# A change to a kernel

A Trainium2 kernel in raw Bass. Each change is traced through the code before it is run; then its result is given, and at the end why.

## The inputs

From the reference program:

~~~python
D_MODEL = 1024
BATCH = 1
SEQ = 128
DEPTH = 2
DEC_BATCH = 1
DEC_SEQ = 256
PAST_LEN = 128
GRID_W = 64
C_CONV = 256
CONV_W = 31
C_FNO = 256
FNO_GROUPS = 4
FNO_GW = C_FNO // FNO_GROUPS
N_HEADS = 8
HEAD_DIM = 64
C_RWKV = N_HEADS * HEAD_DIM
G_RANK = 128
W_RANK = 64
A_RANK = 64
N_DIR = 2
N_BRANCH = 3
D_FF = 2816
N_EXPERTS = 8
TOP_K = 2
D_FF_E = 1408
N_DENSE = (DEPTH + 1) // 2
N_MOE = DEPTH // 2
RMS_EPS = 1e-6
LN_EPS = 1e-5
GN_EPS = 64e-5
OFF_CONV = 0
OFF_FNO = OFF_CONV + 2 * C_CONV
OFF_RWKV = OFF_FNO + C_FNO
N_SHIFT = 3 * C_RWKV + G_RANK + N_DIR * (W_RANK + A_RANK)
OFF_GATE = OFF_RWKV + N_SHIFT
D_IN = OFF_GATE + N_BRANCH * D_MODEL
kernel_name = "hybrid_conv_fnet_rwkv7_diffusion_step"
~~~

The reference program's inputs, by name, type and shape:

~~~text
x_prompt: float32 [1, 128, 1024]
x_sample: float32 [1, 256, 1024]
state_rwkv: float32 [1, 2, 2, 8, 64, 64]
c: float32 [1, 1024]
c_ctx: float32 [1024]
norm1: float32 [2, 1024]
norm2: float32 [2, 1024]
w_ada: float32 [2, 1024, 6144]
b_ada: float32 [2, 6144]
w_in: float32 [2, 1024, 5760]
dw_w: float32 [2, 31, 256]
dw_b: float32 [2, 256]
conv_ln_g: float32 [2, 256]
conv_ln_b: float32 [2, 256]
w_conv_out: float32 [2, 256, 1024]
w_fno_out: float32 [2, 256, 1024]
shift_mu: float32 [2, 1920]
g_up: float32 [2, 128, 512]
dec_w0: float32 [2, 2, 512]
dec_up: float32 [2, 2, 64, 512]
iclr_a0: float32 [2, 2, 512]
iclr_up: float32 [2, 2, 64, 512]
k_k: float32 [2, 512]
k_a: float32 [2, 512]
r_k: float32 [2, 8, 64]
gn_g: float32 [2, 512]
gn_b: float32 [2, 512]
w_rwkv_out: float32 [2, 512, 1024]
w_o: float32 [2, 1024, 1024]
ffn_w_gate: float32 [1, 1024, 2816]
ffn_w_up: float32 [1, 1024, 2816]
ffn_w_down: float32 [1, 2816, 1024]
w_router: float32 [1, 1024, 8]
b_router: float32 [1, 8]
moe_w_gate: float32 [1, 8, 1024, 1408]
moe_w_up: float32 [1, 8, 1024, 1408]
moe_w_down: float32 [1, 8, 1408, 1024]
final_norm: float32 [1024]
~~~

## The kernel

This version passes the check below. Parts that the changes do not touch are left out, as marked.

~~~python
from contextlib import ExitStack
import numpy as np
import concourse.bass as bass
from concourse import mybir
P = 128
DM, DEPTH = 1024, 2
TP, TS = 128, 256
T = TP + TS
SEG = ((0, TP), (TP, T))
KD = DM // P
GRID, CONV_W = 64, 31
CC, CF, CR = 256, 256, 512
# ... lines 13 to 18 left out
LEVELS = 5
NZ = 15
OFF_Z, OFF_G = 768, 2688
DFF, KF = 2816, 22
BRANCHES = (1, 0, 2)
# ... lines 24 to 30 stand in the diff
E_PIECES += [("moe_w_down", k, 1, 0, DM) for k in range(KE - 1)]
E_PIECES += [("moe_w_down", KE - 1, 1, h * DM // 2, DM // 2) for h in range(2)]
NPC = len(E_PIECES)
E_RAW, E_PARTS = NPC // 2, 4
E_AHEAD = E_PARTS - 1
# ... lines 36 to 41 stand in the diff
FILL = 4
F32R = mybir.dt.float32r
I32 = mybir.dt.int32
U32 = mybir.dt.uint32
ALU = mybir.AluOpType
ACT = mybir.ActivationFunctionType
AX = mybir.AxisListType
def tables():
    i = np.arange(P)
    out = {}
    out["ident"] = np.eye(P)
    out["ones"] = np.ones((P, P))
# ... lines 54 to 59 stand in the diff
    c = np.arange(HD)
    ang = 2 * np.pi * (np.outer(c, c) % HD) / HD
    for name, m in (("dft_c", np.cos(ang)), ("dft_s", np.sin(ang))):
        out[name] = np.kron(np.eye(2), m)
    for name, n in (("p", TP), ("s", TS)):
        t = np.arange(n)
        ang = 2 * np.pi * (np.outer(t, t) % n) / n
        scale = 1.0 / np.sqrt(n * HD)
        both = np.stack([np.cos(ang), -np.sin(ang)]) * scale
        out["time_" + name] = both.reshape(2, n // P, P, n).transpose(2, 1, 0, 3).reshape(P, -1)
    s, t = np.arange(C)[:, None], np.arange(C)[None, :]
    both = []
    for strict in (s < t, s > t):
        incl = strict | (s == t)
        both.append(np.concatenate([strict, incl, strict, incl], 1))
    out["pair_mask"] = np.tile(np.concatenate(both, 1), (2, 1))
    lev = []
    for m in range(LEVELS):
        b = 1 << m
        low = (s // (2 * b) == t // (2 * b)) & (s // b > t // b)
        lev += [low, low.T]
    out["level_mask"] = np.tile(np.concatenate(lev, 1), (2, 1))
# ... lines 82 to 88 stand in the diff
        at[k] = (n, v.shape[1])
        n += v.shape[1]
    return at, n
VEC = {
    "A": (("dw_w", 62), ("dw_b", 2), ("conv_ln_g", 2), ("conv_ln_b", 2), ("norm1", 8), ("norm2", 8)),
# ... lines 94 to 97 left out
R_CW, R_RK, R_CNT, R_SL, R_FL, R_PS, R_JL, R_TM = 180, 252, 276, 284, 356, 372, 388, 408
# ... lines 99 to 115 left out
def e_transposes(pe, s, transpose, psum, eprod, i, c):
# ... lines 117 to 120 left out
    for k in range(kn):
        last = transpose(psum[6 + c % 2][:, k * P:(k + 1) * P], eprod[:, (k0 + k) * P:(k0 + k + 1) * P])
# ... lines 123 to 129 left out
def e_rest(eng, s, e_raw, e_w, i, n):
    _, _, kn, _, w = E_PIECES[n % NPC]
    eng.wait_ge(s("e_rounded"), i * NPC + n + 1)
    wr, wl = (p[:, 0:kn * w] for p in e_w[n % E_PARTS])
    eng.tensor_tensor(wl, e_raw[n % E_RAW][:, 0:kn * w], wr.bitcast(F32), ALU.subtract).then_inc(s("e_rest"), 1)
def build(nc, dram, outs, marks):
    yp, ys, new_state = outs
    tcol, ncols = table_columns()
    with ExitStack() as ctx:
# ... lines 139 to 141 left out
        psum = [ctx.enter_context(nc.psum_tensor(f"bank{i}", [P, 512], F32)) for i in range(8)]
        used = {}
        def cut(name, start, n):
            used[name] = (start, start + n)
            assert start + n <= TOTAL, (name, start + n)
            return nc.alloc_sbuf_tensor_at(name, [P, n], F32, offset=base + 4 * start, align_bytes=4)[:, :]
        def parts(name, w, k, *starts):
            return [nc.alloc_sbuf_tensor_at(f"{name}_{part}", [P, k * w], F32R, offset=base + 4 * start, align_bytes=4)[:, :]
                    .rearrange("p (k t) -> p k t", k=k) for part, start in zip(("rounded", "rest"), starts)]
# ... lines 151 to 153 left out
        first = cut("first", o, n_first); o += n_first
# ... lines 155 to 193 left out
        agn1 = cut("agn1", used["BK"][0], NM * T)
# ... lines 195 to 197 left out
        xin = cut("xin", o, 3 * DM).rearrange("p (j d) -> p j d", j=3)
# ... lines 199 to 209 left out
        ada_at = {(l, g): cut(f"ada{l}_{g}", o + 512 * (g - 1) if g else used["adas"][0], 512)
# ... lines 211 to 218 left out
        assert ffn_at + (KF + 6) * T <= used["tok"][0] and used["kk"][1] - used["z"][0] >= KF * T
        ROUTER = TOTAL - 64 - NE
        assert o <= ROUTER, o
        wrt = cut("wrt", ROUTER, 64).rearrange("p (k e) -> p k e", k=KD)
        brt = cut("brt", ROUTER + 64, NE)
        at_ = lambda name: used[name][0]
        merged = [cut(f"merged{k}", at_("Tt") + (4 + k) * T if k < 4 else at_("kk") + (k - 4) * T, T) for k in range(KD)]
        h_parts = {
            "z": parts("h1", T, KD, at_("AR"), at_("BK")),
            "gate": parts("hg", T, KD, at_("AR"), at_("tok")),
            "ffn": parts("h2", T, KD, at_("tok"), at_("vtok")),
            "merged": parts("merged", T, KD, at_("z"), at_("z") + KD * T),
            "prod": parts("prod", T, KF, at_("z"), ffn_at),
        }
        assert at_("z") + 2 * KD * T <= used["cvT"][1]
        NSLOT = 3
        w_parts = [parts(f"weights{i}", P, 4, at_("St") + 1024 * i, at_("St") + 1024 * i + 512) for i in range(NSLOT)]
        branch_parts = [parts("fnp", T, 2, at_("low"), used["cq"][1]), parts("cvp", T, 2, at_("hT"), at_("hT") + 2 * T),
                        parts("yp", T, NM, at_("hT") + 4 * T, at_("Y"))]
        ring_r = [parts(f"ring{i}", 2 * SLOT // 4, 2, at_(f"ring{i}"))[0].rearrange("p a b -> p (a b)") for i in range(RING)]
# ... lines 239 to 253 stand in the diff
        rt_i = rt[:, 560:600].bitcast(I32)
# ... lines 255 to 261 stand in the diff
        BELOW_NORM = min(n for n in range(E_RAW) if used[f"e_raw{n}"][1] > used["sq"][0])
        assert used["e_raw0"][0] >= used["z"][0] + 2 * KD * T
        def tab(name):
            a, n = tcol[name]
            return first[:, a:a + n] if name in FIRST else second[:, a - n_first:a - n_first + n]
        ident, ones, heads, before, iota = (tab(k) for k in ("ident", "ones", "heads", "before", "iota"))
        pair_mask = tab("pair_mask").rearrange("p (d w) -> p d w", d=2)
        level_mask = tab("level_mask").rearrange("p (l w) -> p l w", l=2 * LEVELS)
        time_p = tab("time_p").rearrange("p (j k n) -> p j k n", j=1, k=2)
        time_s = tab("time_s").rearrange("p (j k n) -> p j k n", j=2, k=2)
        eps = {v: tab("eps")[:, i:i + 1] for i, v in enumerate((1e-6, 1e-5, 64e-5))}
# ... lines 273 to 276 left out
                for name, n in VEC[g]:
                    vat[name, l] = (2 * l + gi, r)
                    r += n
        def v(name, l, i=0, n=1):
            g, r = vat[name, l]
# ... lines 282 to 287 stand in the diff
                self.h, self.n = ctx.enter_context(nc.semaphore(name)), 0
        def sem(name):
            if name not in sems:
                sems[name] = Sem(name)
            return sems[name]
        def at(name, *key):
            return sem(name).h, marks.get((name,) + key, 1)
        class Counts:
            def __init__(self, steps):
                self.steps = steps
            def up(self, name, *key, by=1):
                s = sem(name)
                s.n += by
                marks[(name,) + key] = s.n
                if by == 1:
                    self.last = (s.h, s.n)
                return s.h, by
            def step(self):
                return self.up(self.steps)
            def read(self, *job):
                name = f"bank_free{marks.get(('bank',) + job, 0)}"
                self.last = at(name, *job)
                return sem(name).h, 1
# ... lines 311 to 318 left out
        def drained(*job):
            return at(f"bank_free{marks.get(('bank',) + job, 0)}", *job)
# ... lines 321 to 323 left out
        def add(key, src, last):
            blocks.append((key, src, last))
        def halves(key, w, c0, n, last):
            for half in range(2):
                add(key + (half,), cols(w, c0, n, 4 * half), last)
        def add_ada(l, chunks):
            for i in chunks:
                for half in range(2):
                    for j in range(2):
                        add(("ada", l, i, half, j), cols(dram["w_ada"][l], 512 * i + 256 * j, 256, 4 * half), ("ada", l, i, half))
        add_ada(0, range(4))
        for l in range(DEPTH):
# ... lines 336 to 342 left out
            for b in BRANCHES:
                w, k = (("w_conv_out", 2), ("w_fno_out", 2), ("w_rwkv_out", 4))[b]
                for i in range(4):
                    add(("bw", l, b, i, 0), cols(dram[w][l], 256 * i, 256, 0, k), ("br", l, b, 2 * i + 1))
                    halves(("gate", l, b, i), dram["w_in"][l], OFF_G + DM * b + 256 * i, 256, ("gate", l, b, 2 * i + 1))
# ... lines 348 to 395 left out
        def _(sp):
            S = Counts("sync_step")
            for n, (key, (src, k, w), last) in enumerate(blocks):
                if key[0] == "z" and key[2:] == (4, 0):
# ... lines 400 to 402 left out
                    for i, src_ in enumerate((dram["dec_up"][l].rearrange("d r c -> (d r) c"),
                                              dram["iclr_up"][l].rearrange("d r c -> (d r) c"), dram["g_up"][l])):
                        sp.dma_start(low[:, i, :], src_).then_inc(*S.up("low_in", l, by=16))
# ... lines 406 to 414 left out
                sp.dma_start(dst, src).then_inc(*S.up(f"block_in{n % RING}", *key, by=16))
            sp.wait_ge(*at("x_parts", "merged", DEPTH - 1, 3))
            def expert_weights(e, job):
                for n, (name, k0, kn, c0, w) in enumerate(E_PIECES):
                    if job is None and n == BELOW_NORM:
                        sp.wait_ge(*at("h2_ready", DEPTH - 1))
                    if n >= E_RAW and job is None:
                        sp.wait_ge(sem("e_rest").h, n - E_RAW + 1)
                    elif n >= E_RAW:
                        sp.wait_ge(sem("e_rest").h, job * NPC + n - E_RAW + 1)
                    elif job is not None:
                        sp.wait_ge(sem("e_rest").h, (job - 1) * NPC + n - E_RAW + NPC + 1)
                    src = dram[name][0, e].rearrange("(k p) n -> p k n", p=P)[:, k0:k0 + kn, c0:c0 + w]
                    dst = e_raw[n % E_RAW][:, 0:kn * w].rearrange("p (k n) -> p k n", k=kn)
                    sp.dma_start(dst, src).then_inc(sem(e_landed(n)).h, 16)
            expert_weights(0, None)
            sp.wait_ge(*at("jobs_ready"))
# ... lines 432 to 435 left out
            for n in range(E_AHEAD):
                sp.sem_inc(sem(e_landed(n)).h, 16)
            sp.wait_ge(sem("out_stored").h, 16 * 7)
        @block.tensor
        def _(pe):
# ... lines 441 to 456 left out
            def transpose(out, src, n=P):
                return pe.transpose(out, src, ident[0:n, 0:n])
            def mm(out, lhsT, rhs, start, stop):
                return pe.matmul(out, lhsT, rhs, start=start, stop=stop)
# ... lines 461 to 555 left out
            for l in range(DEPTH):
# ... lines 557 to 609 left out
                for m in range(NM):
# ... lines 611 to 614 left out
                    mm(b[:, 0:T], tab("spread")[g, :], ksq[g, 0, :], True, True).then_inc(*E.fill("kkn", l, m))
# ... lines 616 to 863 left out
            s = lambda name: sem(name).h
            pe.sem_inc(s("e_used"), 2)
# ... lines 866 to 870 left out
            def turn_tokens(ks):
                for k in ks:
                    b = begin("htok", k, use=HTOK_BANK[k])
# ... lines 874 to 876 left out
                    last.then_inc(*E.fill("htok", k))
            def h2_pair(g):
                return sem("h2_ready").h, marks.get(("h_even", DEPTH - 1, 1, g), 1)
# ... lines 880 to 886 left out
            for g in range(4):
                pe.wait_ge(*at("h_odd", DEPTH - 1, 1, g))
                pe.wait_ge(*h2_pair(g))
                for k in (2 * g, 2 * g + 1):
                    last = mm(logit[0:NE, 0:T], wrt[:, k, :], hT[:, k, :], k == 0, k == KD - 1)
            last.then_inc(*E.fill("logit"))
            pe.sem_inc(s("e_used"), E_PARTS - 2)
            turn_tokens(range(1))
            b = begin("logit_turned", use=2)
            for j in range(3):
                last = pe.transpose(b[:, j * NE:(j + 1) * NE], lgT[0:NE, j * P:(j + 1) * P], ident[0:NE, 0:NE])
# ... lines 898 to 903 left out
            ch = rt[:, 0:24]
            mm(b[:, 0:24], before, ch, True, False)
            mm(b[:, 8:24], ones, ch[:, 0:16], False, False)
            mm(b[:, 16:24], ones, ch[:, 0:8], False, False)
            for i in range(3):
                last = mm(b[:, 24:32], ones, ch[:, i * NE:(i + 1) * NE], False, i == 2)
# ... lines 910 to 912 left out
            def e_piece(i, n, x, k_out):
                _, k0, kn, _, w = E_PIECES[n]
                pe.wait_ge(s("e_rest"), i * NPC + n + 1)
                wr, wl = e_w[n % E_PARTS]
                for k in range(kn):
                    for c0 in range(0, w, 512):
                        cols_ = slice(k * w + c0, k * w + min(w, c0 + 512))
# ... lines 920 to 924 left out
                last.then_inc(s("e_used"), 1)
            def gather(h, part):
                for j in range(3):
                    last = mm(psum[2 + h][:, :], sel[:, j, :], hT_parts[part][:, j, h * 512:(h + 1) * 512],
# ... lines 929 to 946 stand in the diff
                    pe.wait_ge(s("e_ey"), i * 2 + 2)
                if n_ >= 2:
                    pe.wait_ge(s("e_sc_done"), i * 6 + n_ - 1)
                cols_ = slice(half * 512, (half + 1) * 512)
# ... lines 951 to 954 left out
            pe.wait_ge(s("e_sel"), 1)
            for h in range(2):
                gather(h, 0)
            for k in range(6):
# ... lines 959 to 965 stand in the diff
                pe.wait_ge(s("e_hG"), i * 2 + 2)
                for c in range(3):
                    pe.wait_ge(s("e_prod"), i * 3 + 3 + (1 if c == 2 else 0))
                    if c == 2:
                        slots(i)
                    for n in range(c * CHUNK_PIECES, (c + 1) * CHUNK_PIECES):
                        which = int(E_PIECES[n][0] == "moe_w_up")
# ... lines 973 to 978 stand in the diff
                        e_transposes(pe, s, transpose, psum, eprod, i, c - 1)
                for n in range(3 * CHUNK_PIECES, NPC):
# ... lines 981 to 999 stand in the diff
                    for k in range(4):
                        gate_col = mods[:, DEPTH - 1, 40 + 4 * half + k, t:t + 1].broadcast_to([P, P])
                        last = mm(psum[2 * t + half][:, k * P:(k + 1) * P], gate_col, ident, True, True)
            last.then_inc(*E.up("gate_rows"))
            for n_ in range(6):
                scatter(njobs, n_)
        @block.scalar
        def _(act):
            E = Counts("act_step")
            a = act.activation
            for i, name in enumerate(("c_ctx", "c")):
                act.dma_start(crow[8 * i:8 * i + 8, :], flat(dram[name]).rearrange("(r c) -> r c", c=P))\
                    .then_inc(*E.up("crow_in", by=16))
            act.dma_start(first, dram["tables"][:, 0:n_first]).then_inc(*E.up("first_in", by=16))
            for j in range(3):
                src = dram["x_prompt"][0] if j == 0 else dram["x_sample"][0][(j - 1) * P:j * P, :]
                act.dma_start(xin[:, j, :], src).then_inc(*E.up("x_in", by=16))
            def rows_in(l):
                for g in (2 * l, 2 * l + 1):
                    r = 0
                    for name, n in VEC["AB"[g % 2]]:
                        act.dma_start(rows[r:r + n, g, :], flat(dram[name][l]).rearrange("(r c) -> r c", c=P))\
                            .then_inc(*E.up(f"rows_in{l}", by=16))
                        r += n
            def load_state(l):
                sti = st_in.rearrange("p (h k) -> p h k", h=NH)
                for d in range(2):
                    act.dma_start(sti[64 * d:64 * d + 64, :, :], dram["state_rwkv"][0, l, d].rearrange("h v k -> v h k"))\
                        .then_inc(*E.up("st_in", l, by=16))
            def vectors(l):
                act.wait_ge(*filled("vec", l))
                for g in (2 * l, 2 * l + 1):
                    n = sum(r for _, r in VEC["AB"[g % 2]])
                    ins = a(vec[:, g, 0:n], bank("vec", l)[:, g * P:g * P + n], ACT.Copy)
# ... lines 1034 to 1040 left out
            for k in range(KD):
                act.wait_ge(*filled("xt", k))
                a(xT[:, k, :], bank("xt", k)[:, 0:T], ACT.Copy).then_inc(*E.read("xt", k))
            def ada_copies(l, groups):
                for g in groups:
                    act.wait_ge(*at("block_used", "ada", l, 4 * g + 3, 1))
                    a(ada_at[l, g], psum[4 + g][:, :], ACT.Copy).then_inc(*E.up("ada_copied", l, g))
# ... lines 1048 to 1067 left out
            def convert(n):
# ... lines 1069 to 1076 left out
                a(w_parts[n % NSLOT][0], raw, ACT.Copy).then_inc(*E.up("rounded_ready", *key))
# ... lines 1078 to 1089 left out
            def rounded(phase, l, g, src):
                a(h_parts[phase][0][:, 2 * g:2 * g + 2, :], src, ACT.Copy).then_inc(*E.up("x_rounded", phase, l, g))
            s = lambda name: sem(name).h
            def e_round(i, n0, n1):
                for n in range(n0, n1):
                    _, _, kn, _, w = E_PIECES[n % NPC]
                    act.wait_ge(s("e_used"), i * NPC + n + 1)
                    if n % NPC < E_AHEAD:
                        act.wait_ge(s(e_landed(n % NPC)), i * 16 + 16 * (n // NPC + 1))
                    elif n % E_RAW < E_AHEAD:
                        act.wait_ge(s(e_landed(n)), i * 16 + 16)
                    else:
                        act.wait_ge(s(e_landed(n)), i * (16 * NPC // E_RAW) + 16 * (n // E_RAW + 1))
                    a(e_w[n % E_PARTS][0][:, 0:kn * w], e_raw[n % E_RAW][:, 0:kn * w], ACT.Copy).then_inc(s("e_rounded"), 1)
# ... lines 1104 to 1119 left out
            for l in range(DEPTH):
                squares(l)
                if l == 0:
# ... lines 1123 to 1131 left out
                    act.dma_start(second, dram["tables"][:, n_first:ncols]).then_inc(*E.up("second_in", by=16))
                    act.dma_start(wrt, dram["w_router"][0].rearrange("(k p) e -> p k e", p=P)).then_inc(*E.up("router_in", by=16))
                    act.dma_start(brt, dram["b_router"].broadcast_to([P, NE])).then_inc(*E.up("router_in", by=16))
# ... lines 1135 to 1140 left out
                for m in range(NZ):
                    ahead("z", l, m)
                    act.wait_ge(*filled("z", l, m))
                    a(z[:, m, :], bank("z", l, m)[:, 0:T], ACT.Copy).then_inc(*E.read("z", l, m))
# ... lines 1145 to 1206 left out
                for m in range(2):
                    act.wait_ge(*filled("fno2", l, m))
                    a(fnT[:, m, :], bank("fno2", l, m)[:, 0:T], ACT.Copy).then_inc(*E.read("fno2", l, m))
                exps(0)
                for d in range(2):
                    if d == 1:
                        ada_copies(l, (1, 2))
                    for cp in range(NCP):
                        for i in range(3 if d == 0 else 2):
                            act.wait_ge(*filled("tok", l, d, cp, i))
                            dst = tok[:, i, cp, :] if i < 2 else vtok[:, cp, :]
                            a(dst, bank("tok", l, d, cp, i)[:, :], ACT.Copy).then_inc(*E.read("tok", l, d, cp, i))
# ... lines 1219 to 1224 left out
                    for lev in range(1, LEVELS + 1):
                        for u in range(NCP):
# ... lines 1227 to 1230 left out
                            a(Xs[n % 2], bank("X", l, d, lev, u)[:, :], ACT.Copy).then_inc(*E.read("X", l, d, lev, u))
# ... lines 1232 to 1234 left out
                    for i, step in enumerate(steps(d)):
# ... lines 1236 to 1239 left out
                        a(Wb[i % 2][q, :], bank("W", l, d, i)[q, :], ACT.Copy).then_inc(*E.read("W", l, d, i))
# ... lines 1241 to 1243 left out
                    if d == 0:
                        low_sigmoids(1, 0, range(2, NM))
                        low_sigmoids(1, 1, range(NM))
                        for cp in range(NCP):
# ... lines 1248 to 1250 left out
                            a(Y[:, cp, :], bank("Y", l, d, cp)[:, :], ACT.Copy).then_inc(*E.read("Y", l, d, cp))
# ... lines 1252 to 1256 left out
                    a(so, bank("sf", l, d)[0:64, :], ACT.Copy).then_inc(*E.read("sf", l, d))
                    act.wait_ge(*E.latest())
                    act.dma_start(new_state[0, l, d].rearrange("h v k -> v h k"), so.rearrange("p (h k) -> p h k", h=NH))\
                        .then_inc(*E.up("out_stored", "state", l, d, by=16))
                def branch_rounded(pos, src, g=0):
                    a(branch_parts[pos][0][:, 2 * g:2 * g + 2, :], src, ACT.Copy).then_inc(*E.up("branch_rounded", l, pos, g))
                def branch_convert(pos, m):
# ... lines 1264 to 1268 left out
                    a(high, raw, ACT.Copy).then_inc(*E.up("branch_high", l, pos, m))
# ... lines 1270 to 1276 left out
                for i in range(3 * KD):
# ... lines 1278 to 1317 left out
                    if b_ == 2 and m > 0:
                        act.wait_ge(*at("gated", l, 2, m - 1))
                        a(h_parts["merged"][0][:, m - 1, :], merged[m - 1], ACT.Copy).then_inc(*E.up("m_rounded", l, m - 1))
                act.wait_ge(*at("gated", l, 2, KD - 1))
                a(h_parts["merged"][0][:, KD - 1, :], merged[KD - 1], ACT.Copy).then_inc(*E.up("m_rounded", l, KD - 1))
# ... lines 1323 to 1335 left out
                if l == DEPTH - 1:
                    e_round(0, 0, 1)
                root(l, 1)
                if l == DEPTH - 1:
                    a(stat[:, 95:96], eps[1e-6], ACT.Sigmoid)
                    e_round(0, 1, 2)
                act.wait_ge(*at("modA_ready", l, 1))
                modulate(l, 1)
                if l % 2 == 0:
                    for m in range(KF + 1):
# ... lines 1346 to 1352 left out
                        if m > 0:
                            act.wait_ge(*drained("fu", l, m - 1))
                            a(h_parts["prod"][0][:, m - 1, :], fprod[(m - 1) % 3], ACT.Copy)\
# ... lines 1356 to 1361 left out
            for j in range(2):
                for half in range(2):
                    a(xtok[:, j, half * 512:(half + 1) * 512], bank("xtok", j, half)[:, :], ACT.Copy)\
                        .then_inc(*E.read("xtok", j, half))
            def round_tokens(ks):
                for k in ks:
                    act.wait_ge(*filled("htok", k))
                    flatk = hT_parts[0].rearrange("p j d -> p (j d)")[:, k * 512:(k + 1) * 512]
                    a(flatk, bank("htok", k)[:, :], ACT.Copy).then_inc(*E.up("htok_rounded", k))
            act.wait_ge(*at("out_stored", "state", DEPTH - 1, 1))
            e_round(0, 2, E_AHEAD)
            round_tokens(range(2))
            act.wait_ge(*at("chosen_ready"))
            for i in range(2):
# ... lines 1376 to 1391 stand in the diff
            act.wait_ge(*at("jobs_ready"))
            njobs = act.value_load(rt_i[0:1, 0:1], min_val=NE, max_val=NJOB)
            with act.Fori(0, njobs) as i:
                def e_turn(c):
                    act.wait_ge(s("e_pT_full"), i * 3 + c + 1)
                    src, dst, _ = e_turned(psum, eprodT, c)
                    a(dst, src, ACT.Copy).then_inc(s("e_pT"), 1)
                done = E_AHEAD
                for c, (c0, n) in enumerate(CHUNKS):
                    e_round(i, done, CHUNK_PIECES * (c + 1) + E_PARTS - 1)
                    done = CHUNK_PIECES * (c + 1) + E_PARTS - 1
                    act.wait_ge(s("e_used"), i * NPC + E_PARTS + CHUNK_PIECES * (c + 1))
                    act.wait_ge(s("e_prod"), i * 3 + 3 + c)
                    a(esig[:, 0:n], psum[2 * (c % 2)][:, 0:n], ACT.Sigmoid).then_inc(s("e_sig"), 1)
# ... lines 1406 to 1419 stand in the diff
                for half in range(2):
                    a(ey[0][:, half * 512:(half + 1) * 512], psum[4 + half][:, :], ACT.Copy, scale=wslot).then_inc(s("e_eyr"), 1)
            root_table()
            for j in range(3):
                act.wait_ge(*at("y_sum", j))
                a(htok[:, j, :], yacc[:, j, :], ACT.Square, accum_out=stat[:, 84 + j:85 + j]).then_inc(*E.up("y_squared", j))
                act.wait_ge(*at("y_squared", j))
                a(stat[:, 88 + j:89 + j], stat[:, 84 + j:85 + j], ACT.Sqrt, bias=eps[1e-6], scale=1.0 / DM)\
                    .then_inc(*E.up("y_root", j))
            for j in range(3):
                act.wait_ge(*at("y_ready", j))
                dst = yp[0] if j == 0 else ys[0][(j - 1) * P:j * P, :]
                act.dma_start(dst, yacc[:, j, :]).then_inc(*E.up("out_stored", "y", j, by=16))
        @block.vector
        def _(dve):
            E = Counts("dve_step")
            tt, ts, stt = dve.tensor_tensor, dve.tensor_scalar, dve.scalar_tensor_tensor
            M, A, SUB = ALU.mult, ALU.add, ALU.subtract
# ... lines 1438 to 1446 left out
            def normed(l, which, meanwhile=None):
# ... lines 1448 to 1454 left out
                for g in range(4):
# ... lines 1456 to 1465 left out
                    elif g == 2 and (which == 0 or l % 2 == 0):
                        rest("ffn" if which else "z", l, 1, hT[:, 2:4, :])
            def residual(job, l, gate, which):
                for m in range(KD):
# ... lines 1470 to 1478 left out
                    if job(m)[0] == "fdown":
                        if m < 4:
                            ins.then_inc(sem(f"bank_free{m}").h, 1)
# ... lines 1482 to 1513 left out
            for l in range(DEPTH):
# ... lines 1515 to 1584 left out
                def prep(d):
# ... lines 1586 to 1588 left out
                    for m in range(NM):
                        o_ = slice(m * T, (m + 1) * T)
                        dve.tensor_tensor_scan(tmp4[2][:, o_], tab("reset"), sg[:, o_], 0.0, M, A).then_inc(*E.step())
# ... lines 1592 to 1619 left out
                def later_decay():
                    for m in range(NM):
                        dve.wait_ge(*drained('low', l, 1, 0, m))
                        o_ = slice(m * T, (m + 1) * T)
                        dve.tensor_tensor_scan(cum1[:, o_], tab("reset"), dec1[:, o_], 0.0, M, A).then_inc(*E.step())
# ... lines 1625 to 1839 left out
            def group(a_, n, inner=NE):
                return rt[:, a_:a_ + n * inner].rearrange("p (j e) -> p j e", e=inner)
            lg = rt[:, R_LG:R_LG + 24]
            dve.wait_ge(*filled("logit"))
            dve.tensor_copy(lgT[0:NE, :], bank("logit")[0:NE, 0:T]).then_inc(*E.read("logit"))
            dve.wait_ge(*filled("logit_turned"))
            tt(group(R_LG, 3), bank("logit_turned")[:, 0:24].rearrange("p (j e) -> p j e", e=NE),
               brt.rearrange("p (j e) -> p j e", j=1).broadcast_to([P, 3, NE]), A).then_inc(*E.read("logit_turned"))
            dve.wait_ge(*E.latest())
            for j in range(3):
                dve.max(rt[:, R_MX + 8 * j:R_MX + 8 * j + 8], lg[:, 8 * j:8 * j + 8]).then_inc(*E.step())
            dve.wait_ge(*E.latest())
            mx = group(R_MX, 3)
            tt(rt[:, R_D:R_D + 3], mx[:, :, 0], mx[:, :, 1], SUB).then_inc(*E.step())
            for j in range(3):
                dve.max_index(rt[:, R_IX + 8 * j:R_IX + 8 * j + 8].bitcast(U32), rt[:, R_MX + 8 * j:R_MX + 8 * j + 8],
                                     lg[:, 8 * j:8 * j + 8]).then_inc(*E.step())
            dve.wait_ge(*E.latest())
            dve.tensor_copy(rt[:, R_IF:R_IF + 24], rt[:, R_IX:R_IX + 24].bitcast(U32)).then_inc(*E.step())
            dve.wait_ge(*E.latest())
            code8 = tab("code")[:, 0:NE]
            for i in range(2):
                tt(group(R_OH + 24 * i, 3), code8.rearrange("p (j e) -> p j e", j=1).broadcast_to([P, 3, NE]),
                   group(R_IF, 3)[:, :, i:i + 1].broadcast_to([P, 3, NE]), ALU.is_equal).then_inc(*E.step())
            dve.wait_ge(*E.latest())
            tt(rt[:, 0:24], rt[:, R_OH:R_OH + 24], rt[:, R_OH + 24:R_OH + 48], A).then_inc(*E.up("chosen_ready"))
            def token_rests(ks):
                for k in ks:
                    dve.wait_ge(*at("htok_rounded", k))
                    hi, lo = (p_.rearrange("p j d -> p (j d)")[:, k * 512:(k + 1) * 512] for p_ in hT_parts)
                    tt(lo, bank("htok", k)[:, :], hi.bitcast(F32), SUB).then_inc(*E.read("htok", k))
            token_rests(range(1))
            dve.wait_ge(*filled("rank"))
            rk = rt[:, R_RK:R_RK + 24]
            stt(rk, bank("rank")[:, 0:24], 1.0, rt[:, 0:24], A, M).then_inc(*E.step())
            cnt = rt[:, R_CNT:R_CNT + 8]
            dve.tensor_copy(cnt, bank("rank")[:, 24:32]).then_inc(*E.read("rank"))
            dve.wait_ge(*E.latest())
            by_slot = lambda a_: rt[:, a_:a_ + 72].rearrange("p (j t e) -> p j t e", j=3, t=3)
            for t in range(3):
                ts(by_slot(R_SL)[:, :, t, :], group(R_RK, 3), -1.0 - P * t, None, A).then_inc(*E.step())
            s = lambda name: sem(name).h
            def select_slots(code):
                for j in range(3):
                    ins = ts(sel[:, j, :], iota, rt[:, code(R_SL + 24 * j)], None, ALU.is_equal)
# ... lines 1885 to 1891 stand in the diff
            token_rests(range(1, 6))
            fl = rt[:, R_FL:R_FL + 16]
            for t in range(2):
                ts(fl[:, 8 * t:8 * t + 8], cnt, float(P * (t + 1)), None, ALU.is_gt).then_inc(*E.step())
            dve.wait_ge(*E.latest())
            dve.tensor_tensor_scan(rt[:, R_PS:R_PS + 16], ones[:, 0:16], fl, 0.0, M, A).then_inc(*E.step())
            dve.wait_ge(*E.latest())
            tt(rt[:, R_PS:R_PS + 16], rt[:, R_PS:R_PS + 16], fl, M).then_inc(*E.step())
            jl = rt[:, R_JL:R_JL + 17]
            dve.wait_ge(*E.latest())
            dve.tensor_reduce(jl[:, 0:1], rt[:, R_PS:R_PS + 16], AX.X, ALU.max).then_inc(*E.step())
            dve.wait_ge(*E.latest())
            ts(jl[:, 0:1], jl[:, 0:1], float(NE), None, A).then_inc(*E.step())
            dve.tensor_copy(jl[:, 1:9], code8).then_inc(*E.step())
            extra = group(R_TM, 8, 16)
            tt(extra, rt[:, R_PS:R_PS + 16].rearrange("p (q i) -> p q i", q=1).broadcast_to([P, 8, 16]),
               tab("code")[:, 1:9].rearrange("p (q i) -> p q i", i=1).broadcast_to([P, 8, 16]), ALU.is_equal).then_inc(*E.step())
            dve.wait_ge(*E.latest())
            tt(extra, extra, tab("code")[:, 8:24].rearrange("p (q i) -> p q i", q=1).broadcast_to([P, 8, 16]), M).then_inc(*E.step())
# ... lines 1911 to 1913 left out
            t1 = rt[:, R_TM:R_TM + 17]
            ts(t1, jl, float(NE), -float(NE), ALU.is_ge, M).then_inc(*E.step())
            ts(rt[:, R_TM + 32:R_TM + 49], jl, float(2 * NE), -float(NE), ALU.is_ge, M).then_inc(*E.step())
            dve.wait_ge(*E.latest())
            tt(t1, t1, rt[:, R_TM + 32:R_TM + 49], A).then_inc(*E.step())
# ... lines 1919 to 1921 left out
            dve.tensor_copy(rt_i[:, 1:17], t1[:, 1:17]).then_inc(*E.step())
            dve.tensor_copy(rt_i[:, 0:1], jl[:, 0:1]).then_inc(*E.step())
            dve.tensor_copy(rt_i[:, 17:34], jl).then_inc(*E.up("jobs_ready"))
            dve.wait_ge(*at("zeroed", "yacc"))
            dve.wait_ge(*at("zeroed", "wslot"))
            dve.wait_ge(*at("jobs_ready"))
            dve.sem_inc(s("e_prod"), 3)
            dve.sem_inc(s("e_eyr"), 2)
            njobs = dve.value_load(rt_i[0:1, 0:1], min_val=NE, max_val=NJOB)
# ... lines 1931 to 1940 left out
            def output_rest(i):
                for half in range(2):
                    dve.wait_ge(s("e_eyr"), i * 2 + half + 1)
                    cols_ = slice(half * 512, (half + 1) * 512)
                    stt(ey[1][:, cols_], psum[4 + half][:, :], wslot, ey[0][:, cols_].bitcast(F32), M, SUB).then_inc(s("e_ey"), 1)
            def e_rests(i, n0, n1):
                for n in range(n0, n1):
                    e_rest(dve, s, e_raw, e_w, i, n)
            for i in range(2):
                dve.wait_ge(*at("weights_ready", i))
            for i in range(2):
                oh = group(R_OH + 24 * i, 3)
                tt(oh, oh, group(R_P + 3 * i, 3, 1).broadcast_to([P, 3, NE]), M).then_inc(*E.step())
            dve.wait_ge(*E.latest())
            first_, second_ = (rt[:, R_OH + 24 * i:R_OH + 24 * i + 24].rearrange("p (j t e) -> p j t e", j=3, t=1)
# ... lines 1956 to 1965 stand in the diff
                    src, rounded_, dst = e_turned(psum, eprodT, c)
                    tt(dst, src, rounded_.bitcast(F32), SUB).then_inc(s("e_pT_rest"), 1)
                done = E_AHEAD
                output_rest(i)
                for c, (c0, n) in enumerate(CHUNKS):
                    for n_ in range(3 * c, 3 * c + 3 if c < 2 else 6):
# ... lines 1972 to 1977 stand in the diff
                    tt(esig[:, 0:n], esig[:, 0:n], psum[2 * (c % 2)][:, 0:n], M).then_inc(s("e_silu"), 1)
                    dve.wait_ge(s("e_silu"), i * 3 + c + 1)
# ... lines 1980 to 1990 stand in the diff
                hG_rest(i + 1)
                e_rests(i, GATHERED_AT + E_PARTS, NPC + E_AHEAD)
            output_rest(njobs)
            dve.wait_ge(*at("gate_rows"))
            dve.wait_ge(*at("fin_row_in"))
            dve.wait_ge(*drained("xtok", 2, 1))
            def scaled(j):
                for half in range(2):
                    add_output(njobs, 2 * j + half)
                for half in range(2):
                    y = yacc[:, j, half * 512:(half + 1) * 512]
                    dve.wait_ge(s("e_sc_done"), njobs * 6 + 2 * j + half + 1)
# ... lines 2003 to 2017 left out
        def _(pool):
            E = Counts("pool_step")
            def rests(*kinds, first=0, count=None):
                for n in phase_pieces(*kinds)[first:count]:
# ... lines 2022 to 2025 left out
            def add_square(l, which, k, m):
# ... lines 2027 to 2030 left out
                pool.tensor_tensor(sq[:, k, :], sq[:, k, :], sq[:, m, :], ALU.add).then_inc(*E.up("sq_added", l, which, k))
# ... lines 2032 to 2038 left out
            for l in range(DEPTH):
# ... lines 2040 to 2044 left out
                rests(("z", l), ("cf", l), first=NSLOT)
                pool.wait_ge(*filled("cf", l, 5))
                pool.memset(St, 0.0).then_inc(*E.up("St_zero", l))
                for d in range(2):
                    pool.wait_ge(*filled("pair", l, d, NCP - 1, NH // 2 - 1))
                    for u in range(NCP):
                        pool.tensor_copy(Tt[:, u, :, :], tab("eye64").rearrange("p (a w) -> p a w", a=1).broadcast_to([P, NH, C]))\
# ... lines 2052 to 2058 left out
                for i in range(3 * KD):
                    rests(("gate", l), first=max(2 * i + 2, NSLOT), count=2 * i + 4)
# ... lines 2061 to 2065 left out
                rests(("o", l), first=10, count=13)
                add_square(l, 1, 2, 3)
                rests(("o", l), first=13)
# ... lines 2069 to 2071 left out
                if l % 2 == 0:
                    rests(("fg", l), ("fu", l), ("fd", l), count=NSLOT)
                    x_rests("ffn", l)
                    rests(("fg", l), ("fu", l), ("fd", l), first=NSLOT)
            pool.wait_ge(*filled("o", DEPTH - 1, KD - 1))
            for zero in (ey[0], ey[1], selT):
                pool.memset(zero.bitcast(F32), 0.0).then_inc(*E.step())
            pool.memset(wslot, 0.0).then_inc(*E.up("zeroed", "wslot"))
            e_rest(pool, lambda name: sem(name).h, e_raw, e_w, 0, 0)
# ... lines 2081 to 2086 stand in the diff
        "ffn_w_gate", "ffn_w_up", "ffn_w_down", "w_router", "b_router",
        "moe_w_gate", "moe_w_up", "moe_w_down", "final_norm"]
_OUTS = [(1, TP, DM), (1, TS, DM), (1, DEPTH, 2, NH, HD, HD)]
def kernel(**inputs):
    import concourse.bacc as bacc
    from concourse.bass_utils import run_bass_kernel_spmd as run
    arrays = {n: np.ascontiguousarray(inputs[n]) for n in _INS}
    arrays["tables"] = np.concatenate(list(tables().values()), 1)
    marks = {}
    for _ in range(2):
        nc = bacc.Bacc("TRN2", target_bir_lowering=False, num_devices=1)
        dram = {n: nc.dram_tensor(f"in_{n}", a.shape, F32, kind="ExternalInput").ap() for n, a in arrays.items()}
        outs = [nc.dram_tensor(f"out_{i}", s, F32, kind="ExternalOutput").ap() for i, s in enumerate(_OUTS)]
# ... lines 2100 to 2102 left out
~~~

## The check

Each version is built for the chip and then run in the instruction-level simulator with its race detector on. The run must end, and the outputs must be finite and agree with the reference within bounds. A version can fail by a data race, a semaphore race, a deadlock, NaN or inf, wrong values, a read of memory that it has not written, or a refusal by the build. The simulator fills memory that was never written with NaN and refuses most reads of bytes that still belong to an earlier tile.

## Change 1, to the kernel above

~~~diff
--- before.py
+++ after.py
@@ -24,7 +24,7 @@
 NE, DE, KE = 8, 1408, 11
 CHUNKS = ((0, 512), (512, 512), (1024, 384))
 DOWN = ((0, 4), (4, 4), (8, 3))
-GATHER_AT, GATHERED_AT = 29, 31
+SELECT_AT, SLOTS_AT, ROWS_AT, GATHERED_AT = 20, 20, 27, 31
 HTOK_BANK = (0, 1, 4, 5, 6, 7)
 SCATTER_AT = (3, 5, 7, 9, 11, 13)
 E_PIECES = [(which, 2 * k, 2, c0, n) for c0, n in CHUNKS for which in ("moe_w_gate", "moe_w_up") for k in range(KD // 2)]
@@ -36,6 +36,7 @@
 assert NPC % E_RAW == 0 and NPC % E_PARTS == 0
 CHUNK_PIECES = KD
 NCODE = 3 * NE
+E_RAW_AT = 25640
 NJOB = 16
 DECAY = float(np.exp(-0.5))
 F32 = mybir.dt.float32
@@ -54,6 +55,7 @@
     out["before"] = (i[:, None] < i[None, :]) * 1.0
     out["iota"] = np.tile(np.arange(P), (P, 1))
     out["code"] = np.tile(np.arange(24), (P, 1))
+    out["token"] = i[:, None] + P * np.arange(4)[None, :]
     out["eps"] = np.tile(np.array([1e-6, 1e-5, 64e-5, 0.0]), (P, 1))
     out["heads"] = (i[:, None] // HD == i[None, :] // HD) * 1.0
     out["spread"] = (i[:, None] % 32 == 16 * (i[None, :] // HD)) * 1.0
@@ -82,7 +84,7 @@
     out["eye64"] = np.tile(np.eye(C), (2, 1))
     out["reset"] = np.tile(np.arange(T) % C != 0, (P, 1))
     return {k: np.asarray(v, np.float32) for k, v in out.items()}
-FIRST = ("ident", "ones", "before", "iota", "code", "eps")
+FIRST = ("ident", "ones", "before", "iota", "code", "token", "eps")
 def table_columns():
     at, n = {}, 0
     for k, v in tables().items():
@@ -239,15 +241,18 @@
         wide = [parts(f"wide{i}", P, 4, at_("hT") + 512 * i)[0] for i in range(3)]
         o = low_end
         htok = cut("htok", o, 3 * DM).rearrange("p (j d) -> p j d", j=3)
-        hT_parts = parts("htoken", DM, 3, o, o + 3 * DM); o += 6 * DM
+        hT_parts = parts("htoken", DM, 3, o, o + 3 * DM)
+        hgt = cut("hgt", o, DM); o += 6 * DM
         hG = parts("hG", P, KD, o, o + DM); o += 2 * DM
         eprod = cut("eprod", o, DE); o += DE
-        hgt = cut("hgt", used["eprod"][0], DM)
         ey = [p_[:, 0, :] for p_ in parts("ey", DM, 1, o, o + DM)]; o += 2 * DM
         eprodT = parts("eprodT", P, KE, o, o + DE); o += 2 * DE
         sel, selT = parts("sel", P, 3, o, o + 3 * P); o += 6 * P
-        wsel = cut("wsel", o, 3); o += 3
+        wsel = cut("wsel", o, 6).rearrange("p (j w) -> p j w", w=2); o += 6
         wslot = cut("wslot", o, 1); o += 1
+        wnext = cut("wnext", o, 1); o += 1
+        rows_at = cut("rows_at", o, 1).bitcast(I32); o += 1
+        spare = cut("spare", o, 1); o += 1
         esig = cut("esig", o, 512); o += 512
         lgT = cut("lgT", used["esig"][0], T)
         rt = cut("rt", o, 900); o += 900
@@ -255,7 +260,8 @@
         yacc = cut("yacc", used["hT"][0], 3 * DM).rearrange("p (j d) -> p j d", j=3)
         xtok = cut("xtok", used["xT"][0], 3 * DM).rearrange("p (j d) -> p j d", j=3)
         fin_row = cut("fin_row", o, DM); o += DM
-        o = (o + 7) // 8 * 8
+        assert o <= E_RAW_AT
+        o = E_RAW_AT
         e_raw = [cut(f"e_raw{i}", o + i * DM, DM) for i in range(E_RAW)]; o += E_RAW * DM
         e_w = [[p[:, 0, :] for p in parts(f"e_w{i}", DM, 1, o + 2 * i * DM, o + (2 * i + 1) * DM)] for i in range(E_PARTS)]
         assert o + 2 * E_PARTS * DM <= ROUTER
@@ -282,6 +288,7 @@
             return vec[:, g, r + i:r + i + n]
         def gsig(i):
             return tmp4[3 if i % 8 >= 4 else 0][:, (i % 4) * T:(i % 4 + 1) * T]
+        h_rows = nc.dram_tensor("h_rows", [T, DM], F32, kind="Internal").ap()
         sems = {}
         class Sem:
             def __init__(self, name):
@@ -929,18 +936,22 @@
                               part + j == 0, part == 1 and j == 2)
                 if part == 1:
                     last.then_inc(s("e_gather"), 1)
-            def turn_gathered(i):
+            def turn_gathered(first):
                 for h in range(2):
-                    pe.wait_ge(s("e_hgt"), i * 2 + h + 1)
+                    if first:
+                        pe.wait_ge(s("e_hgt"), h + 1)
                     for k in range(4):
                         last = transpose(psum[h][:, k * P:(k + 1) * P], hgt[:, (4 * h + k) * P:(4 * h + k + 1) * P])
                     last.then_inc(s("e_hT_full"), 1)
             def slots(i):
                 for j in range(3):
-                    transpose(psum[4][:, j * P:(j + 1) * P], sel[:, j, :].bitcast(F32))
+                    last = transpose(psum[4][:, j * P:(j + 1) * P], sel[:, j, :].bitcast(F32))
+                last.then_inc(s("e_selT_full"), 1)
+            def slot_rows(i):
+                pe.wait_ge(s("e_wsel"), i + 1)
                 for j in range(3):
-                    last = mm(psum[5][:, 0:1], sel[:, j, :].bitcast(F32), wsel[:, j:j + 1], j == 0, j == 2)
-                last.then_inc(s("e_selT_full"), 1)
+                    last = mm(psum[5][:, 0:2], sel[:, j, :].bitcast(F32), wsel[:, j, :], j == 0, j == 2)
+                last.then_inc(s("e_slot_full"), 1)
             def scatter(i, n_):
                 j, half = divmod(n_, 2)
                 if n_ == 0:
@@ -959,7 +970,8 @@
                 pe.wait_ge(*drained("htok", k))
             for h in range(2):
                 gather(h, 1)
-            turn_gathered(0)
+            turn_gathered(True)
+            slot_rows(0)
             pe.wait_ge(*at("jobs_ready"))
             njobs = pe.value_load(rt_i[0:1, 0:1], min_val=NE, max_val=NJOB)
             with pe.Fori(0, njobs) as i:
@@ -973,6 +985,8 @@
                         e_piece(i, n, hG, lambda k, c0: (psum[2 * (c % 2) + which], k == 0, k == KD - 1))
                         if n in SCATTER_AT:
                             scatter(i, SCATTER_AT.index(n))
+                        if n == SLOTS_AT:
+                            slot_rows(i + 1)
                     if c == 1:
                         pe.wait_ge(s("e_sc_done"), i * 6 + 6)
                     if c > 0:
@@ -981,19 +995,16 @@
                     k0 = E_PIECES[n][1]
                     if k0 == 0:
                         pe.wait_ge(s("e_selT"), i * 2 + 2)
+                        pe.wait_ge(s("e_rows_at"), i + 2)
                     if k0 == DOWN[1][0]:
                         e_transposes(pe, s, transpose, psum, eprod, i, 2)
                     for c in range(3):
                         if k0 == DOWN[c][0]:
                             pe.wait_ge(s("e_pT_rest"), i * 3 + c + 1)
                     e_piece(i, n, eprodT, lambda k, c0: (psum[4 + (E_PIECES[n][3] + c0) // 512], k == 0, k == KE - 1))
-                    if n == GATHER_AT:
-                        pe.wait_ge(s("e_sel"), i + 2)
-                        for h in range(2):
-                            for part in range(2):
-                                gather(h, part)
-                    elif n == GATHERED_AT:
-                        turn_gathered(i + 1)
+                    if n == GATHERED_AT:
+                        pe.wait_ge(s("e_rows_in"), i * 16 + 16)
+                        turn_gathered(False)
             pe.wait_ge(s("e_hG"), njobs * 2 + 2)
             for t in range(2):
                 for half in range(2):
@@ -1376,16 +1387,16 @@
                 a(rt[:, R_P + 3 * i:R_P + 3 * i + 3], rt[:, R_D:R_D + 3], ACT.Sigmoid, scale=1.0 if i == 0 else -1.0)\
                     .then_inc(*E.up("weights_ready", i))
             round_tokens(range(2, 6))
-            def e_gathered(i):
+            def e_gathered():
                 for h in range(2):
-                    act.wait_ge(s("e_gather"), i * 2 + h + 1)
+                    act.wait_ge(s("e_gather"), h + 1)
                     a(hgt[:, h * 512:(h + 1) * 512], psum[2 + h][:, :], ACT.Copy).then_inc(s("e_hgt"), 1)
             def e_hG_round(i):
                 for h in range(2):
                     act.wait_ge(s("e_hT_full"), i * 2 + h + 1)
                     a(hG[0][:, 4 * h:4 * h + 4, :], psum[h][:, :].rearrange("p (k s) -> p k s", k=4), ACT.Copy)\
                         .then_inc(s("e_hG_rounded"), 1)
-            e_gathered(0)
+            e_gathered()
             act.dma_start(fin_row, dram["final_norm"].rearrange("(o d) -> o d", o=1).broadcast_to([P, DM]))\
                 .then_inc(*E.up("fin_row_in", by=16))
             e_hG_round(0)
@@ -1406,14 +1417,13 @@
                     if c == 1:
                         act.wait_ge(s("e_selT_full"), i + 1)
                         a(selT, psum[4][:, 0:3 * P].rearrange("p (j s) -> p j s", j=3), ACT.Copy).then_inc(s("e_selT"), 1)
-                        a(wslot, psum[5][:, 0:1], ACT.Copy).then_inc(s("e_selT"), 1)
+                        act.wait_ge(s("e_rows_at"), i + 1)
+                        a(wslot, wnext, ACT.Copy).then_inc(s("e_selT"), 1)
                     if c > 0:
                         e_turn(c - 1)
                 e_round(i, done, done + 4)
                 e_turn(2)
-                e_round(i, done + 4, GATHER_AT + E_PARTS)
-                e_gathered(i + 1)
-                e_round(i, GATHER_AT + E_PARTS, GATHERED_AT + E_PARTS)
+                e_round(i, done + 4, GATHERED_AT + E_PARTS)
                 e_hG_round(i + 1)
                 e_round(i, GATHERED_AT + E_PARTS, NPC + E_AHEAD)
                 act.wait_ge(s("e_used"), i * NPC + E_PARTS + NPC)
@@ -1885,7 +1895,7 @@
                 return ins
             def select_weights(code):
                 for j in range(3):
-                    ins = dve.tensor_copy(wsel[:, j:j + 1], rt[:, code(R_CW + 24 * j)])
+                    ins = dve.tensor_copy(wsel[:, j, 0:1], rt[:, code(R_CW + 24 * j)])
                 return ins
             dve.wait_ge(*E.latest())
             select_slots(lambda at_: slice(at_, at_ + 1)).then_inc(s("e_sel"), 1)
@@ -1956,10 +1966,16 @@
                                .broadcast_to([P, 3, 3, NE]) for i in range(2))
             tt(by_slot(R_CW), first_, second_, A).then_inc(*E.step())
             dve.wait_ge(*E.latest())
-            select_weights(lambda at_: slice(at_, at_ + 1))
+            dve.tensor_copy(wsel[:, :, 1], tab("token")[:, 0:3]).then_inc(*E.step())
+            select_weights(lambda at_: slice(at_, at_ + 1)).then_inc(s("e_wsel"), 1)
             hG_rest(0)
             dve.wait_ge(s("e_rest"), 1)
             e_rests(0, 1, E_AHEAD)
+            def slot_values(i):
+                dve.wait_ge(s("e_slot_full"), i + 1)
+                dve.tensor_copy(rows_at, psum[5][:, 1:2])
+                dve.tensor_copy(wnext, psum[5][:, 0:1]).then_inc(s("e_rows_at"), 1)
+            slot_values(0)
             with dve.Fori(0, njobs) as i:
                 def e_turn_rest(c):
                     dve.wait_ge(s("e_pT"), i * 3 + c + 1)
@@ -1972,6 +1988,13 @@
                         e_rests(i, done, SCATTER_AT[n_] + E_AHEAD)
                         done = SCATTER_AT[n_] + E_AHEAD
                         add_output(i, n_)
+                    if c == 2:
+                        e_rests(i, done, SELECT_AT)
+                        dve.wait_ge(s("e_selT_full"), i + 1)
+                        code = dve.value_load(rt_i[0:1, bass.ds(i + 19, 1)], min_val=0, max_val=NCODE - 1)
+                        select_slots(lambda at_: bass.ds(code + at_, 1))
+                        select_weights(lambda at_: bass.ds(code + at_, 1)).then_inc(s("e_wsel"), 1)
+                        done = SELECT_AT
                     e_rests(i, done, CHUNK_PIECES * (c + 1) + E_PARTS - 1)
                     done = CHUNK_PIECES * (c + 1) + E_PARTS - 1
                     dve.wait_ge(s("e_sig"), i * 3 + c + 1)
@@ -1980,11 +2003,8 @@
                     tt(eprod[:, c0:c0 + n], esig[:, 0:n], psum[2 * (c % 2) + 1][:, 0:n], M).then_inc(s("e_prod"), 1)
                     if c > 0:
                         e_turn_rest(c - 1)
-                    if c == 2:
-                        dve.wait_ge(s("e_selT_full"), i + 1)
-                        code = dve.value_load(rt_i[0:1, bass.ds(i + 19, 1)], min_val=0, max_val=NCODE - 1)
-                        select_slots(lambda at_: bass.ds(code + at_, 1))
-                        select_weights(lambda at_: bass.ds(code + at_, 1)).then_inc(s("e_sel"), 1)
+                dve.wait_ge(s("e_selT"), i * 2 + 2)
+                slot_values(i + 1)
                 e_rests(i, done, done + 4)
                 e_turn_rest(2)
                 e_rests(i, done + 4, GATHERED_AT + E_PARTS)
@@ -2081,6 +2101,24 @@
             for k in range(6):
                 pool.wait_ge(*filled("htok", k))
             pool.memset(yacc, 0.0).then_inc(*E.up("zeroed", "yacc"))
+            for k in range(6):
+                pool.wait_ge(*drained("htok", k))
+            for j in range(3):
+                pool.tensor_tensor(htok[:, j, :], hT_parts[0][:, j, :].bitcast(F32), hT_parts[1][:, j, :].bitcast(F32), ALU.add)\
+                    .then_inc(*E.up("row_summed"))
+                pool.wait_ge(*at("row_summed"))
+                pool.dma_start(h_rows[j * P:(j + 1) * P, :], htok[:, j, :]).then_inc(*E.up("rows_stored", by=16))
+            s = lambda name: sem(name).h
+            pool.wait_ge(*at("rows_stored"))
+            pool.wait_ge(s("e_gather"), 2)
+            pool.wait_ge(*at("jobs_ready"))
+            njobs = pool.value_load(rt_i[0:1, 0:1], min_val=NE, max_val=NJOB)
+            with pool.Fori(0, njobs) as i:
+                pool.wait_ge(s("e_rows_at"), i + 2)
+                pool.wait_ge(s("e_hT_full"), i * 2 + 2)
+                pool.memset(spare, 0.0)
+                pool.indirect_dma_start(hgt, None, h_rows, bass.IndirectOffsetOnAxis(rows_at, 0))\
+                    .then_inc(s("e_rows_in"), 16)
 _INS = ["x_prompt", "x_sample", "state_rwkv", "c", "c_ctx", "norm1", "norm2", "w_ada", "b_ada", "w_in",
         "dw_w", "dw_b", "conv_ln_g", "conv_ln_b", "w_conv_out", "w_fno_out", "shift_mu", "g_up",
         "dec_w0", "dec_up", "iclr_a0", "iclr_up", "k_k", "k_a", "r_k", "gn_g", "gn_b", "w_rwkv_out", "w_o",
~~~

### Trace

1. Hunks in order.
 - Constants: `SELECT_AT, SLOTS_AT, ROWS_AT, GATHERED_AT = 20, 20, 27, 31`; `E_RAW_AT = 25640`; new table `token` (4 columns, in `FIRST`).
 - Layout: `hgt` moves from `eprod`'s start to `htoken`'s start; `wsel` becomes [P,3,2]; `wnext`, `rows_at` (int32) and `spare` are new; `e_raw` is pinned. A DRAM tensor `h_rows` [384,1024] is added.
 - PE: `turn_gathered(first)`; `slots` loses its bank 5 product; `slot_rows` writes `psum[5][:,0:2]` and raises `e_slot_full`; the gather inside the loop goes; waits on `e_rows_at` and `e_rows_in` come.
 - ACT: `e_gathered()` runs once; `wslot` comes from `wnext`; the rounding ranges are merged.
 - DVE: `wsel` column 0 holds weights and column 1 token numbers; the selection moves ahead of piece 20; `slot_values` is new.
 - Pool: row sums into `htok`, stores to `h_rows`, then a loop of indirect loads into `hgt`.

2. `hgt`'s new place. `hT_parts = parts("htoken", DM, 3, o, o + 3 * DM)`, then `hgt = cut("hgt", o, DM); o += 6 * DM`. The rounded part covers o to o+3072 and `hgt` covers o to o+1024, so `hgt` is byte for byte `hT_parts[0][:, 0, :]`. Question: is every reader of that slice finished before the first write of `hgt`?

3. The first writer is ACT in `e_gathered()`: `act.wait_ge(s("e_gather"), h + 1)`, then `a(hgt[:, h * 512:(h + 1) * 512], ...)`.
 The readers of the slice are three: the PE gathers of part 0, DVE's `token_rests`, and the new Pool sum.

4. PE readers. Order is gather(0,0), gather(1,0), the `drained("htok", k)` waits, gather(0,1), gather(1,1). `e_gather` rises only on part 1. The Trainium skill's TensorE page states that matmuls start and complete in program order, so at `e_gather` = 1 both part 0 gathers are done. PE is covered.

5. DVE reader. `token_rests` subtracts `hi` and its increment is `E.read("htok", k)`, which is the `drained` value PE waits for before part 1. This reader is covered through PE.

6. Pool reader. After `pool.memset(yacc, 0.0)` it waits `drained("htok", k)` for six k, then runs `pool.tensor_tensor(htok[:, j, :], hT_parts[0][:, j, :].bitcast(F32), ...)`. For j = 0 that reads all 1024 columns of `hgt`'s bytes. It raises `row_summed`.
 Who waits on `row_summed`? Only Pool, `pool.wait_ge(*at("row_summed"))`. `rows_stored` is also waited on only by Pool.

7. Is there an indirect chain from Pool's j = 0 sum to ACT's write? ACT before `e_gathered()` waits on `chosen_ready`, the `htok` fills and `e_gather`. `e_gather` comes from PE, whose printed waits there are `e_sel` and `drained("htok", k)`, both supplied by DVE. DVE's waits on Pool are `zeroed` for `yacc` and `wslot`, posted before the sum. Pool's later signal, `e_rows_in`, comes after `e_hT_full`, well past ACT's write.
 No path orders the read ahead of the write.

8. Timing. Both sides are released by the same six drains. PE then needs six short matmuls for gather(0,1) before ACT may write columns 0 to 511. Pool must finish its `yacc` memset of 3072 columns first, then read 1024 columns from two inputs; the skill puts a GpSimd two-input op near 2.6 cycles per element, so over 2 µs. Overlap is likely, and without an order the detector needs no lucky timing. If the write lands first, rows 0 to 127 of `h_rows` would hold gathered data as well, giving wrong values. This is a finding.

9. The same sum writes `htok`, later written by ACT's `Square`. Each store is waited on at `at("rows_stored")` (48, three DMAs) before the Pool loop, and the loop's `e_rows_in` feeds PE and the end. No fault there. Whether other data still sits in `htok`'s bytes that early rests on left-out layout lines.

10. Pool loop, trip 0: `e_rows_at` >= 2 and `e_hT_full` >= 2. `slot_values(0)` gives 1 and `slot_values(1)`, after the last `e_prod` of trip 0, gives 2. `e_hT_full` = 2 means both halves of the first `turn_gathered` have read `hgt`, and they read it after ACT's `e_hgt`. The load then writes `hgt`, `e_rows_in` goes to 16, and PE at piece 31 waits `i * 16 + 16`. Trip 5 needs 7, 12 and 96, which matches one step per trip.

11. Bank 5. `slot_rows(0)` follows the htok drains and `e_wsel` 1. In trip i, `slot_rows(i + 1)` runs at piece 20, after scatter 0 waited `e_ey` for i*2+2, so `output_rest` has read bank 5. The down product starts after `e_rows_at` i+2, so `slot_values` has read it too. These accesses are ordered.

12. Selection. DVE in c = 2 has `done` = 19, gives rest 19, then waits `e_selT_full` i+1. PE reaches `slots(i)` at the start of c = 2 on `e_prod` i*3+4, posted by DVE's c = 0. PE then does pieces 16 to 19, whose rests DVE gives ahead of its `e_selT_full` wait, and piece 20 after DVE resumes, before `slot_rows(i + 1)` waits `e_wsel` i+2. No cycle appears. `sel` and `wsel` are overwritten only after `slots(i)`, itself later in PE order than `slot_rows(i)`.

13. `wnext`: DVE waits `e_selT` i*2+2, which includes ACT's copy to `wslot`, before `slot_values(i + 1)`. ACT's own wait is `e_rows_at` i+1. Consistent.

14. Operands. `rows_at` is written as int32 from an fp32 token number, and an empty slot gives row 0, in bounds. Pool touches no PSUM: `hgt`, `spare`, `htok` and `hT_parts` are SBUF. The indirect load issues from GpSimd, as the skill requires.

15. Weighing. The loop's semaphores and banks hold up on the printed lines. The unguarded pair is Pool's j = 0 read of `hT_parts[0]` against ACT's first write of `hgt`, present on every schedule and met before the loop. Forecast: the race detector reports a data race there.

Verdict before the run: it fails with a data race (chance of passing: 8 in 100).

### Result

The version failed with a data race.

~~~text
RaceCondition: Single-core race (core 0)
WRITE(htok_164) without proper synchronization with prior op READ(htoken_rounded_165) which is PE instruction #9465, but this WRITE is only synchronized with PE instructions through #9460.
Prior Instruction I-12062 :  PE Matmult wait:S[e_sel]>=1 out=[dt.float32@bank2_set:[[512, 128], [1, 512]]] in=[dt.float32r@htoken_rounded_165_set:[[3072, 128], [1, 512]], dt.float32r@sel_rounded_175_set:[[384, 128], [1, 128]]] start_tensor_calc=True stop_tensor_calc=False tile_size=(128, 128) tile_position=(0, 0) 
Current Instruction I-18320 :  PL TensorTensor wait:S[bank_free7]>=10 out=[dt.float32@htok_164_set:[[3072, 128], [1, 1024]]] in=[dt.float32@htoken_rounded_165_set:[[3072, 128], [1, 1024]], dt.float32@htoken_rest_166_set:[[3072, 128], [1, 1024]]] op=AluOpType.add  update:S[row_summed]++1
~~~

## Trying a fix

The message names another pair than step 8. `htok` and the rounded half of `hT_parts` both start at `o`, so the new Pool sum I-18320 works in place: it writes `htok` over data that PE's part 0 gather, I-12062 (bank2, PE #9465), still reads. Pool's last wait, `bank_free7` >= 10, is a `drained("htok", k)` wait; DVE's drains follow the token fills, so they cover PE only through #9460. Only `e_gather` = 2, raised in part 1, proves both part 0 gathers done. Pool waits for it after the sums; it belongs before them. The same overlap has a second hole: `hgt` covers `htok[:, 0, :]`, and nothing holds ACT's first `hgt` write behind Pool's sum and its store. `e_gathered` must wait for `rows_stored` = 48, which covers both.

~~~diff
--- before.py
+++ after.py
@@ -1389,4 +1389,5 @@
             round_tokens(range(2, 6))
             def e_gathered():
+                act.wait_ge(*at("rows_stored"))
                 for h in range(2):
                     act.wait_ge(s("e_gather"), h + 1)
@@ -2104,4 +2105,5 @@
             for k in range(6):
                 pool.wait_ge(*drained("htok", k))
+            pool.wait_ge(sem("e_gather").h, 2)
             for j in range(3):
                 pool.tensor_tensor(htok[:, j, :], hT_parts[0][:, j, :].bitcast(F32), hT_parts[1][:, j, :].bitcast(F32), ALU.add)\
@@ -2111,5 +2113,4 @@
             s = lambda name: sem(name).h
             pool.wait_ge(*at("rows_stored"))
-            pool.wait_ge(s("e_gather"), 2)
             pool.wait_ge(*at("jobs_ready"))
             njobs = pool.value_load(rt_i[0:1, 0:1], min_val=NE, max_val=NJOB)
~~~

The moved wait puts every in-place sum after all gathers, and the ACT wait puts the first `hgt` write after all three stores. No cycle appears: the gathers need nothing from `e_gathered`, and Pool needs nothing from `e_gathered` before storing. The second build knows the mark 48 although ACT is built before Pool. The remaining risk is a fault in the loop that the first race hid, such as the indirect load or the left-out waits. Chance of passing: 77 in 100.

The patched version failed with a data race.

~~~text
RaceCondition: Single-core race (core 0)
WRITE(spare_181) without proper synchronization with prior op WRITE(spare_181) which is Pool instruction #431, but this WRITE is only synchronized with Pool instructions through #429.
Prior Instruction I-18355 :  PL Memset wait:S[e_hT_full]>=R[Pool_tmp_18352] out=[dt.float32@spare_181_set:[[1, 128], [1, 1]]] mode=Const constant=0 
Current Instruction I-18355 :  PL Memset wait:S[e_hT_full]>=R[Pool_tmp_18352] out=[dt.float32@spare_181_set:[[1, 128], [1, 1]]] mode=Const constant=0 
~~~

### A second try, on top of the first

The `htok` race is gone; the run now reaches the Pool loop and meets a second fault of the change, which that race hid. The message sets the loop's `pool.memset(spare, 0.0)`, I-18355, against itself: one trip writes `spare` while the previous trip's memset, Pool #431, is known complete to Pool only through #429. The memset raises no semaphore. Its waits, `e_rows_at` and `e_hT_full`, come from other engines, and `e_rows_in` counts the load issued behind it, so no count proves that the memset ended. Each memset must post its completion and the next must wait for it. `row_summed` serves: only Pool uses it, it stands at 3 before the loop, and after i memsets at `i + 3`. No other printed loop line of Pool writes through a compute instruction.

~~~diff
--- before.py
+++ after.py
@@ -2118,5 +2118,6 @@
                 pool.wait_ge(s("e_rows_at"), i + 2)
                 pool.wait_ge(s("e_hT_full"), i * 2 + 2)
-                pool.memset(spare, 0.0)
+                pool.wait_ge(s("row_summed"), i + 3)
+                pool.memset(spare, 0.0).then_inc(s("row_summed"), 1)
                 pool.indirect_dma_start(hgt, None, h_rows, bass.IndirectOffsetOnAxis(rows_at, 0))\
                     .then_inc(s("e_rows_in"), 16)
~~~

Trip 0 needs the 3 that the sums already gave; trip i needs i memsets more, each posted in an earlier trip, so the wait neither blocks nor passes early. The name of the semaphore is old, so none is added. Pool alone raises and awaits it, which leaves no semaphore race. What remains is that the later trips are being checked for the first time, so another hidden fault may show. Chance of passing: 76 in 100.

The patched version passed the check.

The run confirms that the trips of Pool's memset are now ordered, and no further fault shows; it was not run on a chip. The first try's waits cure the race on `htok` and `hgt`, but they were never seen passing alone. The second try's wait orders writes of the same 0.0, so there it only quiets the check. The first try's ACT wait gives up the overlap of ACT's first `hgt` copies with Pool's sums and stores. "Only `e_gather` = 2" in the first cause is false: 1 already proves part 0 done, since PE raises it after `gather(0, 1)`.

## Why change 1 failed

The deciding rule is that two names cut at one offset are one buffer, so a wait must cover the readers under both names. Before the change the shared `o` was harmless in the printed code, because `htok`'s printed write was the final `Square`. The Trainium skill's overview page calls unsynchronised access to one memory a real hazard, so a chip is exposed; whether Pool wins there is not run.

The second rule is one that the check applies here: a Pool instruction that writes the same bytes in each trip needs a wait or an explicit drain that proves, directly or through another instruction, that its previous trip is complete. The Trainium skill's GPSIMD page says that consecutive Pool instructions are no barrier between Q7 cores, but here each core serves the same partitions in every trip. All trips write 0.0 and no printed line reads `spare`, so no value depended on this order.

The trace in hindsight. The forecast of a data race was right, but by another pair than the first message's. The pair of steps 7 and 8, Pool's read of `hT_parts[0]` against ACT's write of `hgt`, is also unordered on the printed lines. The patched version orders it by ACT's wait for `rows_stored`.

Step 9 is false in "No fault there", and in saying that `htok`'s bytes rest "on left-out layout lines": both cuts are printed with the same `o`. For the same reason step 3 is false in naming ACT as the first writer of `hgt`'s bytes. The sum for j = 0 writes them too, and nothing ordered it after ACT. Step 3 is also false in counting three readers: Pool's first store reads the same bytes as `htok[:, 0, :]`, and it too was unordered against ACT's write.

Step 8 miscounts: `gather(0, 1)` is three matmuls, from `for j in range(3)`, not six. Its finding does not rest on that number.

Step 7's "DVE's waits on Pool are `zeroed`" omits `dve.wait_ge(s("e_rest"), 1)`, which Pool also posts before the sum; its conclusion stands.

Step 15 is false in calling its pair "The unguarded pair", as if it were alone, and in saying that the loop's semaphores hold up: step 10 follows the loads of the Pool loop but not its memset of `spare`, which the second run reported. The passing run supports the orders that steps 10 to 13 trace, in the simulator only.

To carry over. When an added instruction gives an old buffer a new early writer, look up that buffer's offset and list every reader of the bytes it shares under other names. Then check that the writer's wait covers those readers, not only the ones that use its own name. In a loop, check each writer against its own previous trip too.
